# Moving the first eight expert-row gathers and their dot products earlier, shared among Pool, ACT and DVE under the last query-projection groups

A Trainium2 kernel in raw Bass, reviewed for correctness before it was run.

## The reference

~~~python
import math
import jax, jax.numpy as jnp
from jax import lax
import numpy as np
D_MODEL = 2048
BATCH = 1
SEQ = 256
DEPTH = 1
CHUNK = 64
Q_BLOCK = 128
FOX_HEADS = 8
FOX_HEAD_DIM = 128
FOX_WIDTH = FOX_HEADS * FOX_HEAD_DIM
HG_HEADS = 8
HG_KEY_DIM = 128
HG_VAL_DIM = 128
HG_KW = HG_HEADS * HG_KEY_DIM
HG_VW = HG_HEADS * HG_VAL_DIM
PEER_HEADS = 8
PEER_NKEYS = 128
PEER_EXPERTS = PEER_NKEYS * PEER_NKEYS
PEER_DKEY = 256
PEER_HALF = PEER_DKEY // 2
PEER_TOPK = 16
PEER_TOK_BLOCK = 128
EPS = 1e-6
SPLIT_SIZES = (FOX_WIDTH, FOX_WIDTH, FOX_WIDTH, FOX_HEADS,
               HG_KW, HG_KW, HG_VW, HG_VW,
               D_MODEL, D_MODEL)
N_IN = sum(SPLIT_SIZES)
kernel_name = "fox_hgrn2_peer_gated_hybrid"
def rms_norm(x, g):
    xf = x.astype(jnp.float32)
    y = xf * lax.rsqrt(jnp.mean(xf * xf, axis=-1, keepdims=True) + EPS)
    return (y * g.astype(jnp.float32)).astype(x.dtype)
def split_cols(z):
    idx = np.cumsum(np.array(SPLIT_SIZES))[:-1].tolist()
    return jnp.split(z, idx, axis=-1)
def forgetting_attention(q, k, v, log_f):
    B, S, H, Dh = q.shape
    c = jnp.cumsum(log_f, axis=1)
    cT = c.transpose(0, 2, 1)
    nb = S // Q_BLOCK
    qb = q.reshape(B, nb, Q_BLOCK, H, Dh).transpose(1, 0, 2, 3, 4)
    cb = cT.reshape(B, H, nb, Q_BLOCK).transpose(2, 0, 1, 3)
    kpos = jnp.arange(S)
    scale = Dh ** -0.5
    def block(args):
        i, qi, ci = args
        s = jnp.einsum('bqhd,bkhd->bhqk', qi, k,
                       preferred_element_type=jnp.float32) * scale
        bias = ci[..., :, None] - cT[..., None, :]
        qpos = i * Q_BLOCK + jnp.arange(Q_BLOCK)
        mask = kpos[None, :] <= qpos[:, None]
        logits = jnp.where(mask, s + bias, -jnp.inf)
        p = jax.nn.softmax(logits, axis=-1)
        return jnp.einsum('bhqk,bkhd->bqhd', p.astype(v.dtype), v)
    out = lax.map(block, (jnp.arange(nb), qb, cb))
    return out.transpose(1, 0, 2, 3, 4).reshape(B, S, H, Dh)
def hgrn2_recurrence(q, k, v, log_f):
    B, S, H, K = q.shape
    V = v.shape[-1]
    nc = S // CHUNK
    def to_chunks(a):
        return a.reshape(B, nc, CHUNK, H, a.shape[-1]).transpose(1, 0, 3, 2, 4)
    qc, kc, vc, gc = to_chunks(q), to_chunks(k), to_chunks(v), to_chunks(log_f)
    causal = jnp.tril(jnp.ones((CHUNK, CHUNK), dtype=bool))
    def step(state, inp):
        qt, kt, vt, gt = inp
        b = jnp.cumsum(gt, axis=2)
        diff = b[:, :, :, None, :] - b[:, :, None, :, :]
        decay = jnp.exp(jnp.where(causal[None, None, :, :, None], diff, -jnp.inf))
        attn = jnp.einsum('bhtk,bhsk,bhtsk->bhts', qt, kt, decay)
        o = (jnp.einsum('bhts,bhsv->bhtv', attn, vt)
             + jnp.einsum('bhtk,bhkv->bhtv', qt * jnp.exp(b), state))
        b_last = b[:, :, -1:, :]
        new_state = (jnp.exp(b_last[:, :, 0, :])[..., None] * state
                     + jnp.einsum('bhsk,bhsv->bhkv', kt * jnp.exp(b_last - b), vt))
        return new_state, o
    s0 = jnp.zeros((B, H, K, V), jnp.float32)
    _, o = lax.scan(step, s0, (qc, kc, vc, gc))
    return o.transpose(1, 0, 3, 2, 4).reshape(B, S, H, V)
def peer_layer(x, wq, keys, U, Vt):
    B, S, D = x.shape
    T = B * S
    xt = x.reshape(T, D)
    q = (xt @ wq).reshape(T, PEER_HEADS, 2, PEER_HALF)
    scores = jnp.einsum('thcd,hcnd->thcn', q, keys,
                        preferred_element_type=jnp.float32)
    s_top, i_top = lax.top_k(scores, PEER_TOPK)
    cand = s_top[:, :, 0, :, None] + s_top[:, :, 1, None, :]
    cand_idx = i_top[:, :, 0, :, None] * PEER_NKEYS + i_top[:, :, 1, None, :]
    best, pos = lax.top_k(cand.reshape(T, PEER_HEADS, PEER_TOPK * PEER_TOPK), PEER_TOPK)
    idx = jnp.take_along_axis(
        cand_idx.reshape(T, PEER_HEADS, PEER_TOPK * PEER_TOPK), pos, axis=-1)
    gate = jax.nn.softmax(best, axis=-1).astype(x.dtype)
    nb = T // PEER_TOK_BLOCK
    def blk(args):
        xb, ib, gb = args
        u = U[ib]
        hid = jax.nn.gelu(jnp.einsum('td,thkd->thk', xb, u))
        v = Vt[ib]
        return jnp.einsum('thk,thkd->td', gb * hid, v)
    out = lax.map(blk, (xt.reshape(nb, PEER_TOK_BLOCK, D),
                        idx.reshape(nb, PEER_TOK_BLOCK, PEER_HEADS, PEER_TOPK),
                        gate.reshape(nb, PEER_TOK_BLOCK, PEER_HEADS, PEER_TOPK)))
    return out.reshape(B, S, D)
def setup_inputs(seed: int = 0) -> dict:
    key = jax.random.key(seed)
    ks = jax.random.split(key, 16)
    f32 = jnp.float32
    nrm = lambda k, shape, s: (jax.random.normal(k, shape, f32) * s)
    return {
        "x": nrm(ks[0], (BATCH, SEQ, D_MODEL), 1.0),
        "norm1_g": 1.0 + nrm(ks[1], (DEPTH, D_MODEL), 0.02),
        "w_in": nrm(ks[2], (DEPTH, D_MODEL, N_IN), D_MODEL ** -0.5),
        "fox_f_bias": 2.0 + nrm(ks[3], (DEPTH, FOX_HEADS), 0.1),
        "hg_lb_logits": nrm(ks[4], (DEPTH + 1, HG_KW), 0.1),
        "hg_norm_g": 1.0 + nrm(ks[5], (DEPTH, HG_VW), 0.02),
        "w_a_up": nrm(ks[6], (DEPTH, FOX_WIDTH, D_MODEL), FOX_WIDTH ** -0.5),
        "w_b_up": nrm(ks[7], (DEPTH, HG_VW, D_MODEL), HG_VW ** -0.5),
        "w_o": nrm(ks[8], (DEPTH, D_MODEL, D_MODEL), D_MODEL ** -0.5),
        "norm2_g": 1.0 + nrm(ks[9], (DEPTH, D_MODEL), 0.02),
        "peer_wq": nrm(ks[10], (DEPTH, D_MODEL, PEER_HEADS * PEER_DKEY), D_MODEL ** -0.5),
        "peer_keys": nrm(ks[11], (DEPTH, PEER_HEADS, 2, PEER_NKEYS, PEER_HALF), PEER_HALF ** -0.5),
        "peer_u": nrm(ks[12], (DEPTH, PEER_EXPERTS, D_MODEL), D_MODEL ** -0.5),
        "peer_v": nrm(ks[13], (DEPTH, PEER_EXPERTS, D_MODEL), (PEER_HEADS * PEER_TOPK) ** -0.5),
        "norm_f_g": 1.0 + nrm(ks[14], (D_MODEL,), 0.02),
    }
def reference(x, norm1_g, w_in, fox_f_bias, hg_lb_logits, hg_norm_g, w_a_up, w_b_up,
              w_o, norm2_g, peer_wq, peer_keys, peer_u, peer_v, norm_f_g):
    B, S, D = x.shape
    lb_all = jnp.cumsum(jax.nn.softmax(hg_lb_logits.astype(jnp.float32), axis=0), axis=0)
    for l in range(DEPTH):
        h = rms_norm(x, norm1_g[l])
        z = h @ w_in[l]
        fq, fk, fv, ff, hq, hf, hi, hgate, ga, gb = split_cols(z)
        log_fa = jax.nn.log_sigmoid(ff.astype(jnp.float32) + fox_f_bias[l].astype(jnp.float32))
        shp = (B, S, FOX_HEADS, FOX_HEAD_DIM)
        ya = forgetting_attention(fq.reshape(shp), fk.reshape(shp), fv.reshape(shp), log_fa)
        ya = ya.reshape(B, S, FOX_WIDTH) @ w_a_up[l]
        lb = lb_all[l]
        f_gate = lb + (1.0 - lb) * jax.nn.sigmoid(hf.astype(jnp.float32))
        log_fb = jnp.log(f_gate).reshape(B, S, HG_HEADS, HG_KEY_DIM)
        k_in = (1.0 - f_gate).reshape(B, S, HG_HEADS, HG_KEY_DIM)
        q_in = jax.nn.silu(hq.astype(jnp.float32)).reshape(B, S, HG_HEADS, HG_KEY_DIM)
        v_in = hi.astype(jnp.float32).reshape(B, S, HG_HEADS, HG_VAL_DIM)
        ob = hgrn2_recurrence(q_in, k_in, v_in, log_fb)
        ob = ob * lax.rsqrt(jnp.mean(ob * ob, axis=-1, keepdims=True) + EPS)
        ob = ob.reshape(B, S, HG_VW) * hg_norm_g[l].astype(jnp.float32)
        ob = (ob * jax.nn.silu(hgate.astype(jnp.float32))).astype(x.dtype)
        yb = ob @ w_b_up[l]
        merged = jax.nn.sigmoid(ga) * ya + jax.nn.sigmoid(gb) * yb
        x = x + merged @ w_o[l]
        h2 = rms_norm(x, norm2_g[l])
        x = x + peer_layer(h2, peer_wq[l], peer_keys[l], peer_u[l], peer_v[l])
    return rms_norm(x, norm_f_g)
_drawn_inputs = setup_inputs
def setup_inputs(seed=0):
    import zlib
    import numpy as np
    out = dict(_drawn_inputs(seed))
    spreads = {}
    factors = {'norm1_g': 4.518,
     'fox_f_bias': 3.882,
     'hg_lb_logits': 8.0,
     'hg_norm_g': 21.357,
     'norm2_g': 64.0,
     'norm_f_g': 7.763}
    for name, (base, spread) in spreads.items():
        noise = np.random.default_rng([zlib.crc32(name.encode()), seed]).standard_normal(out[name].shape)
        drawn = base * np.exp(spread * noise) if base else spread * noise
        out[name] = __import__('jax').numpy.asarray(drawn.astype(out[name].dtype))
    for name, factor in factors.items():
        out[name] = (out[name] * factor).astype(out[name].dtype)
    return out
~~~

## The kernel before

This version passed the check below.

Parts that the change does not touch are left out, as marked.

~~~python
import numpy as np
import concourse.bass as bass
from concourse import mybir
from contextlib import ExitStack
P = 128
S = 256
NT = S // P
D = 2048
KD = D // P
H = 8
HW = H * P
GW = 512
FB = GW // P
CH = 64
EPS = 1e-6
TOPK = 16
NSEL = H * TOPK
SCALE = float(P) ** -0.5
COL_FQ, COL_FV, COL_FF = 0, 2 * HW, 3 * HW
COL_HQ = COL_FF + H
COL_HI = COL_HQ + 2 * HW
COL_GA = COL_HI + 2 * HW
COL_GB = COL_GA + D
G_HQF, G_HIG, G_FQK, G_FV, G_GA, G_AUP, G_GB, G_WO, G_WQ, G_END = 0, 4, 8, 12, 14, 18, 22, 30, 34, 38
UK = 4
def units_of(g):
    narrow = G_AUP <= g < G_GB or (G_GB <= g < G_WO and (g - G_GB) % 2)
    return (HW if narrow else D) // P // UK
UNIT0 = [sum(units_of(i) for i in range(g)) for g in range(G_END + 1)]
LEVELS = 8
MASKED = LEVELS - 1
SLOTS = 8
GATHERS = NT * NSEL
FOUR = 4
FIRST_FROM = 72
GROUPS = GATHERS // FOUR
ROW_AT = (24, 152, 32, 40, 48, 56, 64, 72, 80, 88)
LAST_TEN = 124
SC = 4
CW = 704
DW = D - CW
VHALF = (slice(0, 768), slice(768, DW))
YHALF = (slice(CW, CW + DW // 2), slice(CW + DW // 2, D))
VPIECES = (((0, 512), (512, 768)), ((768, 1024), (1024, DW)))
VBANKS = ((0, 512), (512, 1024), (1024, DW))
BLOCKS = P
BATCHES = P // SC
CRING = 5
WIDE_FROM = 14 * CRING
RAWS = 3
WHOLE_FROM = 32
PIECES = 4
SPREAD_FROM, SPREAD_TWICE = 35, 57
IJ_GROUP = 45
ACT_WEIGHTS = SPREAD_TWICE - SPREAD_FROM
AHEAD_FROM = 47
PLACES = 16
RING = 8
NEG = -1.0e30
TANH_A, TANH_B = 0.7978845608028654, 0.044715
def scratch_uses():
    uses = [("vectors", 0)] + [(f"h{n}", n % 2) for n in range(4)]
    for lv in range(MASKED):
        uses += [(f"level{lv}a", 0), (f"level{lv}b", 1)]
    uses += [("across", 0), ("forget", 1), ("diagonala", 0), ("diagonalb", 1),
             ("cumulative", 0), ("o1", 1), ("qk0", 0), ("o0", 1)]
    for pair in range(4):
        uses += [(f"pT{pair}", 1)] + [(f"qk{pair + 1}", 0)] * (pair < 3) + [(f"pv{pair}", 1)]
    uses += [("ob1", 0), ("ob0", 1)]
    uses += [(f"keys{n}", n) for n in range(2)]
    uses += [(f"merged{n}", n % 2) for n in range(4)]
    uses += [(f"h2{n}", n % 2) for n in range(4)]
    uses += [(f"score{n}", n % 2) for n in range(4)]
    return uses
USES = scratch_uses()
def half_of(name):
    return dict(USES)[name]
def use_number(name):
    half, count = half_of(name), 0
    for other, h in USES:
        count += h == half
        if other == name:
            return count
def on_pool(q):
    return q % FOUR == FOUR - 1 and FOUR <= q < GATHERS - 1
def buffer_of(q):
    if q < FOUR:
        return q
    if q < LAST_TEN:
        return (q - FOUR) % len(ROW_AT)
    return 2 + (q - LAST_TEN) % SLOTS
def uses_before(q, j):
    return sum(buffer_of(p) == j for p in range(q))
def spread(g):
    twice = 2 * max(0, g - SPREAD_TWICE)
    first = max(0, min(g, SPREAD_TWICE) - SPREAD_FROM) + twice
    return range(min(BATCHES, first), min(BATCHES, first + (g >= SPREAD_FROM) + (g >= SPREAD_TWICE)))
def parts(g):
    first = 3 + g + (g + 3) // 4
    return range(min(56, first), min(56, first + 1 + (g % 4 == 0)))
def maker(n):
    return "act" if n < 12 or n % RING == 3 and n >= PLACES else "pool"
def place(n):
    return n if n < PLACES else n % RING
def last_in_place(n):
    return n - PLACES if n < PLACES + RING else n - RING
def start_at(s):
    return s % CRING if s < WIDE_FROM else (s - WIDE_FROM) % (2 * CRING)
def starts_before(s):
    return [p for p in range(s) if start_at(p) == start_at(s)]
def halves(a, size):
    blocks = a.rearrange("p (n u h) -> p n u h", u=2, h=size // 2)
    return blocks[:, :, 0, :], blocks[:, :, 1, :]
class Chain:
    def __init__(self, engine, sem):
# ... lines 116 to 125 left out
def build(nc, x, norm1_g, w_in, fox_f_bias, hg_lb_logits, hg_norm_g, w_a_up, w_b_up, w_o, norm2_g,
          peer_wq, peer_keys, peer_u, v_gather, v_dense, norm_f_g, out):
    fp32, u32, f32r = mybir.dt.float32, mybir.dt.uint32, mybir.dt.float32r
    ALU, ACT, AX = mybir.AluOpType, mybir.ActivationFunctionType, mybir.AxisListType
# ... lines 130 to 140 left out
    with ctx:
        def sb(name, shape, dt=fp32):
            return ctx.enter_context(nc.sbuf_tensor(name, shape, dt))
        def sem(name):
            return ctx.enter_context(nc.semaphore(name))
# ... lines 146 to 158 left out
        KB = 256
        arena_at = (nc.sbuf_base + 31) // 32 * 32
        sb("arena", [P, 202 * KB])
        def at(name, kib, shape, dt=fp32):
            return nc.alloc_sbuf_tensor_at(name, [P, *shape], dt, offset=arena_at + int(kib * 1024))
        X = at("X", 0, [NT, D])
        hT_hi = at("hT_hi", 16, [KD, S], f32r)
# ... lines 166 to 168 left out
        w_lo = at("w_lo", 80, [2, UK, GW], f32r)
        slots = [at(f"slots{j}", kib, [D]) for j, kib in enumerate(ROW_AT)]
        scores = [at("scores0", 16, [16, P]), at("scores1", 160, [16, P])]
        Z1 = at("Z1", 96, [16 * S])
# ... lines 173 to 198 left out
        def carve(name, *shape, dt=fp32):
            lo, room[0] = room[0], room[0] + int(np.prod(shape)) * 4
            assert room[0] <= 16 * 1024
            return nc.alloc_sbuf_tensor_at(name, [P, *shape], dt, offset=arena_at + 96 * 1024 + lo)
        hid_sum = fox_mask[:, :].rearrange("p (t k) -> p t k", t=NT)
        weight, gate, hid = carve("weight", NT, NSEL), carve("gate", NSEL), carve("hid", 2, NSEL)
        ijT, gateT = carve("ijT", NT, 2, P), carve("gateT", NT, P)
        hot_a, hot_b = carve("hot_a", 2, SC, P), carve("hot_b", 2, SC, P)
# ... lines 207 to 209 left out
        def spare(name, *shape, dt=fp32):
            lo, spot[0] = spot[0], spot[0] + int(np.prod(shape)) * 4
            assert spot[0] <= 12 * 1024
            return nc.alloc_sbuf_tensor_at(name, [P, *shape], dt, offset=arena_at + 184 * 1024 + lo)
        topv, topf, topi = spare("topv", 16, TOPK), spare("topf", 16, TOPK), spare("topi", 16, TOPK, dt=u32)
        best = spare("best", NT, NSEL)
        expert = at("expert", 200, [NT, NSEL], u32)
        bpos, bposf, rest = spare("bpos", 3, NSEL, dt=u32), spare("bposf", 3, NSEL), spare("rest", 2 * P)
        ij = spare("ij", NT, 2, NSEL)
# ... lines 219 to 243 left out
        acc = ctx.enter_context(nc.psum_tensor("acc", [P, 2, 2 * GW], fp32))
        scr = ctx.enter_context(nc.psum_tensor("scr", [P, 2, 2 * GW], fp32))
# ... lines 246 to 298 left out
        def _(sp):
# ... lines 300 to 308 left out
            def load_loop(g0, groups, src, col0):
                n = units_of(g0)
                with sp.Fori(0, groups) as i:
                    for m in range(n):
                        load(src, ds(col0 + i * GW, GW), m, UNIT0[g0] + m + i * n)
# ... lines 314 to 322 left out
            load_loop(G_AUP, 4, w_a_d, 0)
            with sp.Fori(0, 4) as i:
                for m in range(units_of(G_GB)):
                    load(w_in_d, ds(COL_GB + i * GW, GW), m, UNIT0[G_GB] + m + 6 * i)
                for m in range(units_of(G_GB + 1)):
                    load(w_b_d, ds(i * GW, GW), m, UNIT0[G_GB + 1] + m + 6 * i)
            load_loop(G_WO, 4, w_o_d, 0)
            load_loop(G_WQ, 4, wq_d, 0)
            def load_v(n):
                sp.dma_start(v_raw[n % RAWS][:, :], v_dense[:, n, :]).then_inc(v_landed[n % RAWS], 16)
# ... lines 333 to 350 left out
        def _(pool):
# ... lines 352 to 396 left out
                           ).then_inc(hg_gain_in, 16)
            pool.wait_ge(ya_split, 2)
            pool.dma_start(keys_sb, keys_d).then_inc(keys_in, 16)
            pool.wait_ge(merged_split, 4)
            pool.dma_start(gain2, norm2_g.partition_broadcast(P).rearrange("q l f -> q (l f)")).then_inc(gain2_in, 16)
            def gather(q):
                t, k, j = q // NSEL, q % NSEL, buffer_of(q)
                if k % (2 * TOPK) == 0:
                    pool.wait_ge(expert_ready, q // (2 * TOPK) + 1)
                if q == 0:
                    pool.wait_ge(group_done, G_WQ)
                if q == 2 * FOUR:
                    pool.wait_ge(group_done, G_END)
                if uses_before(q, j):
                    pool.wait_ge(row_used[j], uses_before(q, j))
                pool.sem_inc(granted, 1)
                pool.indirect_dma_start(slots[j][:, :], None, u_rows,
                                        bass.IndirectOffsetOnAxis(ap=expert[:, t, k:k + 1], axis=0)
                                        ).then_inc(row_landed[j], 16)
            def product(q):
                j = buffer_of(q)
                pool.wait_ge(row_landed[j], 16 * (uses_before(q, j) + 1))
                g.tensor_tensor(slots[j][:, :], slots[j][:, :], N1[:, q // NSEL, :], ALU.mult).then_inc(product_ready, 1)
            pool.wait_ge(h2_ready, NT)
            for n in range(GROUPS):
                for q in range(FOUR * n, FOUR * n + FOUR):
                    gather(q)
                if on_pool(FOUR * n - 1):
                    product(FOUR * n - 1)
            pool.wait_ge(ij_ready, 2)
            for n in range(BATCHES):
                if maker(n) == "pool":
                    if n >= PLACES:
                        pool.wait_ge(hot_used, 2 + BATCHES + last_in_place(n) + 1)
                        pool.sem_inc(granted, 1)
                    elif n == 12:
                        pool.wait_ge(product_ready, sum(map(on_pool, range(GATHERS))))
                    for c in range(SC):
                        last = g.tensor_scalar(hot_a1[place(n)][:, c, :], iota_p, ijT[:, 1, 0, n * SC + c:n * SC + c + 1],
                                               None, ALU.is_equal)
                    last.then_inc(a_ready[1], 1)
            pool.wait_ge(h_used, 2)
            for s in range(NT * NSEL):
                if s == NSEL:
                    pool.wait_ge(v_used, 2 * P // PIECES)
                    pool.dma_start(gain_f[:, :], norm_f_g.rearrange("(l f) -> l f", l=1).partition_broadcast(P)
                                   .rearrange("q l f -> q (l f)")).then_inc(gain_f_in, 16)
                if s == CRING - 1:
                    pool.wait_ge(scattered, 2 + NT * P // SC)
                j, used = start_at(s), starts_before(s)
                if s == WIDE_FROM + CRING:
                    pool.wait_ge(e_ready, WHOLE_FROM // 2)
# ... lines 449 to 451 left out
                pool.indirect_dma_start(starts[j][:, :], None, v_gather[:, :],
                                        bass.IndirectOffsetOnAxis(ap=expert[:, s // NSEL, s % NSEL:s % NSEL + 1], axis=0)
                                        ).then_inc(start_landed[j], 16)
        @block.scalar
        def _(act):
            a = nc.scalar
            def hi(g, m, i=0, per=0):
                u = UNIT0[g] + m
                act.wait_ge(raw_landed[m % 2], (u // 2 + 1) * 16 + i * per * 8)
                if u >= 2 or per:
                    act.wait_ge(unit_done, u - 1 + i * per)
                a.activation(w_hi[:, m % 2, :, :], raw[:, m % 2, :, :], ACT.Copy).then_inc(hi_ready, 1)
            def group(g):
                for m in range(units_of(g)):
                    hi(g, m)
            act.wait_ge(x_in[1], 16)
            a.activation(N1[:, 1, :], X[:, 1, :], ACT.Square, accum_out=stat[:, 0, 1:2]).then_inc(squared, 1)
            act.wait_ge(mean_ready, 1)
            a.activation(stat[:, 2, 0:NT], stat[:, 1, 0:NT], ACT.Sqrt).then_inc(root_ready, 1)
            hi(0, 0)
            def split_hi(name, to, ready):
                half = half_of(name)
                act.wait_ge(scr_ready[half], use_number(name))
                a.activation(to, scr[:, half, :].rearrange("p (k s) -> p k s", k=to.shape[1]),
                             ACT.Copy).then_inc(ready, 1)
            split_hi("h0", hT_hi[:, 0:4, :], h_hi_ready)
            hi(0, 1)
# ... lines 479 to 485 left out
            act.wait_ge(small_in, 32)
            a.activation(wff_hi[:, :, :], wff[:, :, :], ACT.Copy).then_inc(wff_hi_ready, 1)
            for g in range(1, G_HIG):
                group(g)
            hi(G_HIG, 0)
            hi(G_HIG, 1)
# ... lines 492 to 501 left out
            hi(G_HIG + 1, 3)
            group(G_HIG + 2)
            group(G_HIG + 3)
            def decay(lv):
                act.wait_ge(diff_ready, lv + 1)
# ... lines 507 to 529 left out
            hi(G_FV, 3)
            group(G_FV + 1)
            def exps(pair):
                for n in range(4 * pair, 4 * pair + 4):
# ... lines 534 to 537 left out
                    a.activation(p, p, ACT.Exp, bias=fstat[:, 0, n:n + 1],
                                 accum_out=fstat[:, 1, n:n + 1]).then_inc(exp_ready, 1)
            def gate_a(n):
                act.wait_ge(group_done, G_GA + n + 1)
# ... lines 542 to 552 left out
            def hi_ya(n):
                act.wait_ge(ya_in, n + 1)
                a.activation(ya_hi[:, 4 * n:4 * n + 4, :], yaT[:, 4 * n:4 * n + 4, :], ACT.Copy).then_inc(ya_hi_ready, 1)
            hi_ya(0)
            hi(G_AUP, 0)
# ... lines 558 to 560 left out
            for n in range(1, 4):
                group(G_AUP + n)
                if n == 2:
                    act.wait_ge(mean_ready, 2)
# ... lines 565 to 571 left out
            for n in range(4):
                if n:
                    group(G_GB + 2 * n)
                group(G_GB + 2 * n + 1)
                act.wait_ge(group_done, G_GB + 2 * n + 1)
                act.wait_ge(gb_used, 1 + n)
# ... lines 578 to 590 left out
            def square_x(n):
                act.wait_ge(normed, 4 + n + 1)
                for t in range(NT):
                    done = 1 + NT * n + t
                    act.wait_ge(squared, done)
                    a.activation(squares[:, done % 4, :], X[:, t, n * GW:(n + 1) * GW], ACT.Square,
                                 accum_out=stat[:, 5, 4 * t + n:4 * t + n + 1]).then_inc(squared, 1)
            for n in range(4):
                g = G_WO + n + 1
                hi(g, 0)
                hi(g, 1)
                hi(g, 2)
                square_x(n)
                if n < 3:
                    hi(g, 3)
                split_hi(f"h2{n}", h2T_hi[:, 4 * n:4 * n + 4, :], h_hi_ready)
            hi(G_WQ, 3)
            act.wait_ge(mean_ready, 3)
            a.activation(stat[:, 2, 0:NT], stat[:, 1, 0:NT], ACT.Sqrt).then_inc(root_ready, 1)
            hi(G_WQ + 1, 0)
            hi(G_WQ + 1, 1)
            act.wait_ge(r_ready, 1)
            for t in range(NT):
                a.activation(N1[:, t, :], N1[:, t, :], ACT.Copy, scale=stat[:, 3, t:t + 1]).then_inc(h2_ready, 1)
            hi(G_WQ + 1, 2)
            hi(G_WQ + 1, 3)
            with act.Fori(0, 2) as i:
                for m in range(4):
                    hi(G_WQ + 2, m, i, 4)
            def rows_to_psum(t):
                act.wait_ge(h2_ready, NT)
                if t:
                    for q in range(NSEL - SLOTS, NSEL):
                        if not on_pool(q):
                            act.wait_ge(row_used[buffer_of(q)], uses_before(q + 1, buffer_of(q)))
                for half in range(2):
                    if t == 0:
                        act.wait_ge(acc_free[half], 1 + G_END // 2)
                    a.activation(acc[:, half, :], N1[:, t, half * 2 * GW:(half + 1) * 2 * GW], ACT.Copy
                                 ).then_inc(h2_rows, 1)
            def sum_product(q):
                act.wait_ge(product_ready, sum(map(on_pool, range(q + 1))))
                row = slots[buffer_of(q)][:, :]
                a.activation(row, row, ACT.Copy, accum_out=hid_sum[:, q // NSEL, q % NSEL:q % NSEL + 1]
                             ).then_inc(row_used[buffer_of(q)], 1)
            def weight_curves(t):
                act.wait_ge(shifted, t + 1)
                a.activation(gate[:, :], gate[:, :], ACT.Exp).then_inc(gate_exp, 1)
                act.wait_ge(tanh_in, t + 1)
                a.activation(hid[:, 0, :], hid[:, 0, :], ACT.Tanh).then_inc(tanh_ready, 1)
            def scatter_out(t, n):
                act.wait_ge(hot_used, 2 + t * BATCHES + n + 1)
                src = scatter_bank[n % 4 if t else n % 2].rearrange("p (s a) -> p s a", a=P)
                tokens = slice(n * SC, (n + 1) * SC)
                if t:
                    a.activation(weight_of1[:, :, tokens].rearrange("p a s -> p s a"), src, ACT.Copy
                                 ).then_inc(scattered, 1)
                    return
                for q in range(PIECES):
                    w = P // PIECES
                    to = weight_of[t][q][:, :, tokens].rearrange("p a s -> p s a")
                    last = a.activation(to, src[:, :, q * w:(q + 1) * w], ACT.Copy)
                last.then_inc(scattered, 1)
            def hot_first(t, n):
                if t == 0:
                    act.wait_ge(hot_used, 1 + n)
                elif n >= PLACES:
                    act.wait_ge(hot_used, 2 + BATCHES + last_in_place(n) + 1)
                elif n == RING:
                    act.wait_ge(h_used, 1)
                to = hot_a1[place(n)][:, :, :] if t else hot_a[:, n % 2, :, :]
                for c in range(SC):
                    last = a.activation(to[:, c, :], iota_p, ACT.Abs, scale=-1.0,
                                        bias=ijT[:, t, 0, n * SC + c:n * SC + c + 1])
                last.then_inc(a_dist, 1)
                made[0] += 1
                act.wait_ge(a_dist, made[0])
                last = a.activation(to, to, ACT.Relu, scale=-1.0, bias=1.0)
                if t == 0 and n < ACT_WEIGHTS:
                    last.then_inc(a_one, 1)
                    act.wait_ge(a_one, n + 1)
                    for c in range(SC):
                        last = a.activation(to[:, c, :], to[:, c, :], ACT.Copy,
                                            scale=gateT[:, 0, n * SC + c:n * SC + c + 1])
                last.then_inc(a_ready[2 if t else 0], 1)
            made = [0]
            rows_to_psum(0)
            for i in range(GROUPS):
                if i == GROUPS // 2 - 1:
                    rows_to_psum(1)
                if on_pool(FOUR * i + FOUR - 1):
                    sum_product(FOUR * i + FOUR - 1)
                if i == GROUPS // 2 + 1:
                    weight_curves(0)
                if i == SPREAD_FROM:
                    act.wait_ge(gateT_ready, 1)
                    hot_first(0, 0)
                for n in spread(i):
                    if n + 1 < BATCHES:
                        hot_first(0, n + 1)
                    scatter_out(0, n)
                if i == AHEAD_FROM:
                    act.wait_ge(ij_ready, 2)
                if AHEAD_FROM <= i < AHEAD_FROM + PLACES and maker(i - AHEAD_FROM) == "act":
                    hot_first(1, i - AHEAD_FROM)
            weight_curves(1)
            for n in range(BATCHES):
                if n + 6 < BATCHES and n + 6 >= PLACES and maker(n + 6) == "act":
                    hot_first(1, n + 6)
                scatter_out(1, n)
            act.wait_ge(scattered, 2 + NT * P // SC)
            def high_e(pair):
                if pair >= 2:
                    act.wait_ge(v_used, 4 * pair - 4)
                q, at0 = 2 * pair // (P // PIECES), 2 * pair % (P // PIECES)
                for t in range(NT):
                    last = a.activation(e_hi[:, pair % 2, t, :],
                                        weight_of[t][q][:, at0:at0 + 2, :].rearrange("p a s -> p (a s)"), ACT.Copy)
                last.then_inc(e_hi_ready, 1)
            def square_first(t):
                act.wait_ge(x_added, (t + 1) * NSEL)
                a.activation(y_first[:, t, :], X[:, t, 0:CW], ACT.Square, accum_out=stat[:, 5, t:t + 1]
                             ).then_inc(squared, 1)
            high_e(0)
            for n in range(BLOCKS):
                act.wait_ge(v_landed[n % RAWS], 16 * (n // RAWS + 1))
                if n >= 2:
                    act.wait_ge(v_used, 2 * (n - 2) + 2)
                a.activation(v_hi[:, n % 2, :], v_raw[n % RAWS][:, :], ACT.Copy).then_inc(v_hi_ready, 1)
                if n % 2 and n + 1 < BLOCKS:
                    high_e((n + 1) // 2)
                if n == FIRST_FROM:
# ... lines 723 to 727 left out
            for t in range(NT):
                act.wait_ge(y_summed, t + 1)
                a.activation(junk, X[:, t, CW:D], ACT.Square, accum_out=stat[:, 5, NT + t:NT + t + 1]
                             ).then_inc(squared, 1)
                act.wait_ge(squared, 1 + 5 * NT + t + 1)
            act.wait_ge(mean_ready, 4)
            a.activation(stat[:, 2, 0:NT], stat[:, 1, 0:NT], ACT.Sqrt).then_inc(root_ready, 1)
            for t in range(NT):
                act.wait_ge(first_gained, t + 1)
                act.wait_ge(r_ready, 2)
                a.activation(y_first[:, t, :], y_first[:, t, :], ACT.Copy, scale=stat[:, 3, t:t + 1]
                             ).then_inc(first_out, 1)
        @block.vector
        def _(dve):
# ... lines 742 to 752 left out
            def scratch(name):
                dve.wait_ge(scr_ready[half_of(name)], use_number(name))
                return half_of(name)
            def inverse_root(n, width, count):
                m, root, r, s = (stat[:, k, 0:n] for k in (1, 2, 3, 4))
# ... lines 758 to 777 left out
            link(v.scalar_tensor_tensor(out=N1[:, 0, :], in0=X[:, 0, :], scalar=1.0, in1=X[:, 0, :],
                                        op0=ALU.mult, op1=ALU.mult, accum_out=stat[:, 0, 0:1]))
            dve.wait_ge(squared, 1)
            inverse_root(NT, D, 1)
# ... lines 782 to 1107 left out
            for n in range(3):
# ... lines 1109 to 1114 left out
                lo_h(n, True)
            lo(G_WQ, 0)
            lo(G_WQ, 1)
            add_residual(3)
            lo(G_WQ, 2)
            lo_h(3, True)
            lo(G_WQ, 3)
            dve.wait_ge(squared, 1 + 4 * NT)
            link(v.tensor_reduce(stat[:, 0, 0:NT], stat[:, 5, 0:4 * NT].rearrange("p (t n) -> p t n", t=NT),
# ... lines 1124 to 1135 left out
            def select_part(t, pair, part):
                us, hs = slice(4 * pair, 4 * pair + 4), slice(2 * pair, 2 * pair + 2)
                ks = slice(2 * pair * TOPK, 2 * (pair + 1) * TOPK)
                tv = topv[:, us, :].rearrange("p (h c) k -> p h c k", c=2)
                if t or pair:
                    places, second, tops = iota16_ps, top_second, topf_ps
                    decoded, column, flat = bpos_ps, ij_ps, expert_ps
# ... lines 1143 to 1164 left out
                if part in (6, 7):
# ... lines 1166 to 1170 left out
                    link(v.tensor_tensor(hot4, hot4, tops[:, :, c, :].unsqueeze(2).to_broadcast([P, 2, TOPK, TOPK]),
                                         ALU.mult))
                    if c == 1 and column is not None:
                        link(v.tensor_reduce(column, hots, AX.X, ALU.add))
                        link(v.tensor_copy(ij[:, t, 1, ks], column))
# ... lines 1176 to 1185 left out
            def copy_q(n):
                copy_group(G_WQ + n, T2[:, D + n % 2 * 2 * GW:D + (n % 2 + 1) * 2 * GW])
                copied(G_WQ + n)
                dve.sem_inc(q_copied, 1)
            def copy_scores(n):
# ... lines 1191 to 1195 left out
                dve.sem_inc(scr_free[half], 1)
            def dot(q):
                t, k, j = q // NSEL, q % NSEL, buffer_of(q)
                row = N1[:, t, :]
                if q >= FOUR and k >= 2:
                    dve.wait_ge(h2_rows, 2 * t + 2)
                    row = acc[:, :, :].rearrange("p a n -> p (a n)")
                dve.wait_ge(row_landed[j], 16 * (uses_before(q, j) + 1))
                v.scalar_tensor_tensor(out=slots[j][:, :], in0=slots[j][:, :], scalar=1.0, in1=row,
                                       op0=ALU.mult, op1=ALU.mult, accum_out=hid_sum[:, t, k:k + 1]
                                       ).then_inc(row_used[j], 1)
            lo(G_WQ + 1, 0)
            copy_q(0)
            lo(G_WQ + 1, 1)
            copy_scores(0)
            select_part(0, 0, 0)
            lo(G_WQ + 1, 2)
            select_part(0, 0, 1)
            select_part(0, 0, 2)
            lo(G_WQ + 1, 3)
            select_part(0, 0, 3)
            select_part(0, 0, 4)
            lo(G_WQ + 2, 0)
            select_part(0, 0, 5)
            lo(G_WQ + 2, 1)
            copy_q(1)
            select_part(0, 0, 6)
            lo(G_WQ + 2, 2)
            select_part(0, 0, 7)
            copy_scores(1)
            lo(G_WQ + 2, 3)
            dve.wait_ge(h2_ready, NT)
            lo(G_WQ + 3, 0)
            dot(0)
            lo(G_WQ + 3, 1)
            copy_q(2)
            dot(1)
            lo(G_WQ + 3, 2)
            copy_scores(2)
            dot(2)
            lo(G_WQ + 3, 3)
            dot(3)
            copy_q(3)
            later_part(0)
            later_part(1)
            copy_scores(3)
            v.tensor_copy(iota_ps, iota_p)
            link(v.tensor_copy(iota16_ps, iota16[:, :]))
            later_part(2)
            def hot_second(t, n):
                dve.wait_ge(hot_used, max(2 + BATCHES, BATCHES + n) if t else 1 + n)
                to = hot_b1[n % 3] if t else hot_b[:, n % 2, :, :]
                if t == 0 and n < ACT_WEIGHTS:
                    v.tensor_tensor(to, iota_ps.unsqueeze(1).to_broadcast([P, SC, P]),
                                    ijT[:, 0, 1, n * SC:(n + 1) * SC].unsqueeze(2).to_broadcast([P, SC, P]),
                                    ALU.is_equal).then_inc(b_hot_ready, 1)
                    return
                for c in range(SC):
                    token = slice(n * SC + c, n * SC + c + 1)
                    last = v.tensor_scalar(to[:, c, :], iota_p if t else iota_ps, ijT[:, t, 1, token], gateT[:, t, token],
                                           ALU.is_equal, ALU.mult)
                last.then_inc(b_hot_ready, 1)
            def weights(t):
                for j in range(len(ROW_AT)):
                    dve.wait_ge(row_used[j], uses_before((t + 1) * NSEL, j))
                g3 = gate[:, :].rearrange("p (h k) -> p h k", h=H)
                b3 = best[:, t, :].rearrange("p (h k) -> p h k", h=H)
                v.tensor_tensor(g3, b3, b3[:, :, 0:1].to_broadcast([P, H, TOPK]), ALU.subtract).then_inc(shifted, 1)
                dve.wait_ge(gate_exp, t + 1)
                link(v.tensor_reduce(gsum[:, 0, :], g3, AX.X, ALU.add))
                link(v.reciprocal(gsum[:, 1, :], gsum[:, 0, :]))
                link(v.tensor_tensor(g3, g3, gsum[:, 1, :].unsqueeze(2).to_broadcast([P, H, TOPK]), ALU.mult))
                z, w = hid_sum[:, t, :], hid[:, 0, :]
                link(v.tensor_tensor(w, z, z, ALU.mult))
                link(v.tensor_scalar(w, w, TANH_A * TANH_B, TANH_A, ALU.mult, ALU.add))
                v.tensor_tensor(w, w, z, ALU.mult).then_inc(tanh_in, 1)
                dve.wait_ge(tanh_ready, t + 1)
                link(v.scalar_tensor_tensor(out=hid[:, 1, :], in0=w, scalar=1.0, in1=z, op0=ALU.add, op1=ALU.mult))
                v.scalar_tensor_tensor(out=weight[:, t, :], in0=hid[:, 1, :], scalar=0.5, in1=gate[:, :],
                                       op0=ALU.mult, op1=ALU.mult).then_inc(weight_ready, 1)
                dve.wait_ge(weight_ready, t + 1)
            def copy_ij(t):
                dve.wait_ge(ij_landed, t + 1)
                v.tensor_copy(ijT[:, t, :, :], scr[:, 0, 0:2 * P].rearrange("p (c s) -> p c s", c=2)
                              ).then_inc(ij_ready, 1)
                dve.wait_ge(ij_ready, t + 1)
            def copy_gate(t):
                dve.wait_ge(gate_landed, t + 1)
                v.tensor_copy(gateT[:, t, :], scr[:, 0, 0:P]).then_inc(gateT_ready, 1)
                dve.wait_ge(gateT_ready, t + 1)
            for i in range(GROUPS):
                for q in range(FOUR * i, FOUR * i + FOUR):
                    if q >= FOUR and not on_pool(q):
                        dot(q)
                    if q % FOUR == 1:
                        for n in parts(i):
                            later_part(n)
                if i == GROUPS // 2 - 1:
                    copy_ij(0)
                if i == GROUPS // 2 + 1:
                    weights(0)
                    dve.sem_inc(h_used, 1)
                if i == GROUPS // 2 + 2:
                    copy_gate(0)
                if i == IJ_GROUP:
                    copy_ij(1)
                for n in spread(i):
                    hot_second(0, n)
            weights(1)
            dve.sem_inc(h_used, 1)
            copy_gate(1)
            for n in range(BATCHES):
                hot_second(1, n)
            def low_e(pair):
                dve.wait_ge(e_hi_ready, pair + 1)
                q, at0 = 2 * pair // (P // PIECES), 2 * pair % (P // PIECES)
                for t in range(NT):
# ... lines 1313 to 1316 left out
            def add_start(s):
                t, k = s // NSEL, s % NSEL
                dve.wait_ge(start_landed[start_at(s)], 16 * (len(starts_before(s)) + 1))
                if s:
# ... lines 1321 to 1330 left out
            for n in range(BLOCKS):
# ... lines 1332 to 1339 left out
                else:
# ... lines 1341 to 1347 left out
                    add_start(2 * n + 1)
                if n % 2 and n + 1 < BLOCKS:
                    low_e((n + 1) // 2)
                if n == FIRST_FROM + 2:
                    gain_first(0)
            dve.wait_ge(x_added, NT * NSEL)
            gain_first(1)
            y = [acc[:, :, :].rearrange("p a n -> p (a n)"), scr[:, :, :].rearrange("p a n -> p (a n)")]
# ... lines 1356 to 1367 left out
        def _(pe):
            t_ = nc.tensor
            def enter(name):
                if use_number(name) > 1:
                    pe.wait_ge(scr_free[half_of(name)], use_number(name) - 1)
                return half_of(name)
            def done(name, last):
                last.then_inc(scr_ready[half_of(name)], 1)
            def transposed_unit(g, m, src, i=0, per=0):
# ... lines 1377 to 1381 left out
                for k in range(UK):
                    kk = m * UK + k
                    for f in range(FB):
                        to, cols = acc[:, g % 2, f * S:(f + 1) * S], slice(f * P, (f + 1) * P)
                        wh, wl = w_hi[:, m % 2, k, cols], w_lo[:, m % 2, k, cols]
                        last_k = end and k == UK - 1
                        t_.matmul(to, wh, hi_[:, kk, :], start=kk == 0 and f % 2 == 0, stop=False,
                                  skip_group_check=True)
                        t_.matmul(to, wh, lo_[:, kk, :], start=False, stop=False, skip_group_check=True)
                        last = t_.matmul(to, wl, hi_[:, kk, :], start=False, stop=last_k, skip_group_check=True)
                last.then_inc(unit_done, 1)
            def natural_unit(g, m, src, i=0, per=0):
# ... lines 1394 to 1398 left out
                for k in range(UK):
                    kk = m * UK + k
                    for t in range(NT):
# ... lines 1402 to 1404 left out
                        last = t_.matmul(to, lo_[:, kk, cols], w_hi[:, m % 2, k, :], start=False,
                                         stop=end and k == UK - 1)
                last.then_inc(unit_done, 1)
            def finish(g, i=0, per=0):
                pe.wait_ge(unit_done, UNIT0[g + 1] + i * per)
                pe.sem_inc(group_done, 1)
            def loop_two(g0, unit, src, split=None):
                n = units_of(g0)
                with pe.Fori(0, 2) as i:
                    for g in (g0, g0 + 1):
                        for m in range(n):
                            if split is not None:
                                pe.wait_ge(split, m + 1)
                            unit(g, m, src, i, 2 * n)
# ... lines 1419 to 1640 left out
            def scatter(t, n):
# ... lines 1642 to 1644 left out
                else:
                    by = maker(n)
                    pe.wait_ge(a_ready[("pool", "act").index(by) + 1], sum(maker(m) == by for m in range(n + 1)))
                pe.wait_ge(b_hot_ready, t * BATCHES + 1 + n)
                for c in range(SC):
# ... lines 1650 to 1689 left out
_INS = ["x", "norm1_g", "w_in", "fox_f_bias", "hg_lb_logits", "hg_norm_g", "w_a_up", "w_b_up", "w_o", "norm2_g",
        "peer_wq", "peer_keys", "peer_u", "v_gather", "v_dense", "norm_f_g"]
def kernel(**inputs):
# ... lines 1693 to 1701 left out
    for name in _INS:
        a = np.ascontiguousarray(laid[name])
        arrays[f"in_{name}"] = a
        args.append(nc.dram_tensor(f"in_{name}", a.shape, mybir.dt.from_np(a.dtype), kind="ExternalInput").ap())
    args.append(nc.dram_tensor("out_0", (1, S, D), mybir.dt.float32, kind="ExternalOutput").ap())
# ... lines 1707 to 1709 left out
~~~

## The change

The change starts work on the first eight gathered rows while the last `G_WQ` weight groups are still being split and multiplied. Rows 1, 3 and 5 are multiplied on Pool and summed on ACT, and DVE takes rows 0, 2, 4 and 6 between its `lo` steps, with row 7 left for the main loop. To interleave the sums, ACT's two-trip `Fori` over the last two groups is unrolled. More gathers are then in flight, and less dot-product work remains for the main loop.

~~~diff
--- before.py
+++ after.py
@@ -31,8 +31,9 @@
 MASKED = LEVELS - 1
 SLOTS = 8
 GATHERS = NT * NSEL
 FOUR = 4
+EARLY, EARLY_POOL = 8, (1, 3, 5)
 FIRST_FROM = 72
 GROUPS = GATHERS // FOUR
 ROW_AT = (24, 152, 32, 40, 48, 56, 64, 72, 80, 88)
 LAST_TEN = 124
@@ -81,9 +82,9 @@
         count += h == half
         if other == name:
             return count
 def on_pool(q):
-    return q % FOUR == FOUR - 1 and FOUR <= q < GATHERS - 1
+    return q in EARLY_POOL or q % FOUR == FOUR - 1 and EARLY <= q < GATHERS - 1
 def buffer_of(q):
     if q < FOUR:
         return q
     if q < LAST_TEN:
@@ -417,12 +418,21 @@
                 j = buffer_of(q)
                 pool.wait_ge(row_landed[j], 16 * (uses_before(q, j) + 1))
                 g.tensor_tensor(slots[j][:, :], slots[j][:, :], N1[:, q // NSEL, :], ALU.mult).then_inc(product_ready, 1)
             pool.wait_ge(h2_ready, NT)
-            for n in range(GROUPS):
+            for q in range(4):
+                gather(q)
+            product(1)
+            gather(4)
+            product(3)
+            gather(5)
+            gather(6)
+            product(5)
+            gather(7)
+            for n in range(EARLY // FOUR, GROUPS):
                 for q in range(FOUR * n, FOUR * n + FOUR):
                     gather(q)
-                if on_pool(FOUR * n - 1):
+                if FOUR * n > EARLY and on_pool(FOUR * n - 1):
                     product(FOUR * n - 1)
             pool.wait_ge(ij_ready, 2)
             for n in range(BATCHES):
                 if maker(n) == "pool":
@@ -613,11 +623,21 @@
             for t in range(NT):
                 a.activation(N1[:, t, :], N1[:, t, :], ACT.Copy, scale=stat[:, 3, t:t + 1]).then_inc(h2_ready, 1)
             hi(G_WQ + 1, 2)
             hi(G_WQ + 1, 3)
-            with act.Fori(0, 2) as i:
-                for m in range(4):
-                    hi(G_WQ + 2, m, i, 4)
+            group(G_WQ + 2)
+            def sum_product(q):
+                act.wait_ge(product_ready, sum(map(on_pool, range(q + 1))))
+                row = slots[buffer_of(q)][:, :]
+                a.activation(row, row, ACT.Copy, accum_out=hid_sum[:, q // NSEL, q % NSEL:q % NSEL + 1]
+                             ).then_inc(row_used[buffer_of(q)], 1)
+            hi(G_WQ + 3, 0)
+            sum_product(1)
+            hi(G_WQ + 3, 1)
+            sum_product(3)
+            hi(G_WQ + 3, 2)
+            hi(G_WQ + 3, 3)
+            sum_product(5)
             def rows_to_psum(t):
                 act.wait_ge(h2_ready, NT)
                 if t:
                     for q in range(NSEL - SLOTS, NSEL):
@@ -627,13 +647,8 @@
                     if t == 0:
                         act.wait_ge(acc_free[half], 1 + G_END // 2)
                     a.activation(acc[:, half, :], N1[:, t, half * 2 * GW:(half + 1) * 2 * GW], ACT.Copy
                                  ).then_inc(h2_rows, 1)
-            def sum_product(q):
-                act.wait_ge(product_ready, sum(map(on_pool, range(q + 1))))
-                row = slots[buffer_of(q)][:, :]
-                a.activation(row, row, ACT.Copy, accum_out=hid_sum[:, q // NSEL, q % NSEL:q % NSEL + 1]
-                             ).then_inc(row_used[buffer_of(q)], 1)
             def weight_curves(t):
                 act.wait_ge(shifted, t + 1)
                 a.activation(gate[:, :], gate[:, :], ACT.Exp).then_inc(gate_exp, 1)
                 act.wait_ge(tanh_in, t + 1)
@@ -677,9 +692,9 @@
             rows_to_psum(0)
             for i in range(GROUPS):
                 if i == GROUPS // 2 - 1:
                     rows_to_psum(1)
-                if on_pool(FOUR * i + FOUR - 1):
+                if FOUR * i >= EARLY and on_pool(FOUR * i + FOUR - 1):
                     sum_product(FOUR * i + FOUR - 1)
                 if i == GROUPS // 2 + 1:
                     weight_curves(0)
                 if i == SPREAD_FROM:
@@ -1228,14 +1243,14 @@
             lo(G_WQ + 3, 0)
             dot(0)
             lo(G_WQ + 3, 1)
             copy_q(2)
-            dot(1)
+            dot(2)
             lo(G_WQ + 3, 2)
             copy_scores(2)
-            dot(2)
+            dot(4)
             lo(G_WQ + 3, 3)
-            dot(3)
+            dot(6)
             copy_q(3)
             later_part(0)
             later_part(1)
             copy_scores(3)
@@ -1284,9 +1299,9 @@
                 v.tensor_copy(gateT[:, t, :], scr[:, 0, 0:P]).then_inc(gateT_ready, 1)
                 dve.wait_ge(gateT_ready, t + 1)
             for i in range(GROUPS):
                 for q in range(FOUR * i, FOUR * i + FOUR):
-                    if q >= FOUR and not on_pool(q):
+                    if q == EARLY - 1 or q >= EARLY and not on_pool(q):
                         dot(q)
                     if q % FOUR == 1:
                         for n in parts(i):
                             later_part(n)
~~~

## The check

The check is the build for the chip, then a run in the instruction-level simulator with its race detector on. The run must end, and the outputs must be finite and agree with the reference within bounds. The ways it can end:

A. it passes
B. a data race: two accesses to the same memory (SBUF, PSUM or DRAM) that nothing orders, a PSUM bank conflict among them
C. a semaphore race: a wait that different increments can meet, or an increment or clear that is not ordered with a wait and can change what the wait sees
D. deadlock or hang: instructions wait on each other for ever, whether the build finds the cycle, the simulator stops, or the run times out
E. NaN or inf turns up in an output or on the way
F. wrong values: finite, but they differ from the reference by more than the check allows
G. a read of memory that was never written or still holds another tile's data, or an access out of bounds
H. the build refuses the kernel: no space, an operand or instruction that the hardware rules do not allow, or a check of the builder such as low-precision accumulation
I. the chip stops the program with an error

## The review, before the run

**Unrolled ACT splits: safe.** In the loop, trip 1 waited for `(u // 2 + 1) * 16 + 32` on `raw_landed` and `u - 1 + 4` on `unit_done`. `hi(G_WQ + 3, m)` has `u` larger by 4, which gives the same two numbers.

**`product_ready`: safe.** `on_pool` now holds for 1, 3, 5 and 11, 15, …, 251, which is 3 + 61 = 64. Pool issues the products in that order: three explicit ones, then `product(4n-1)` for n = 3..63. `sum_product(1)`, `(3)`, `(5)` and `(11)` wait for 1, 2, 3 and 4. The `n == 12` wait computes 64, which is reached.

**Each row consumed once: safe.** DVE takes 0, 2, 4 and 6 early, then 7 through `q == EARLY - 1`. From 8 on it takes every row that is not on Pool. ACT's main loop skips groups 0 and 1 through `FOUR * i >= EARLY`.

**Slot reuse: safe.**
- Rows 4 to 7 reuse buffers 0 to 3. Each gather waits for `row_used[j]` to reach 1, from `dot(0)`, `sum_product(1)`, `dot(2)` and `sum_product(3)`.
- Buffer 3 is released by ACT and then by DVE. `dot(7)` needs the second landing, which needs the first release, so the two increments are ordered.
- Row 8 still waits for `group_done` at `G_END` before writing over the weight buffers.

**Pool against ACT and DVE up to `dot(2)`: no cycle.** `product(1)` needs only its gather and `h2_ready`. `gather(4)` needs `dot(0)`, which needs `hi(G_WQ + 3, 0)`, already issued. `sum_product(3)` needs `product(3)`, which follows `gather(4)`. `gather(6)` needs `dot(2)`.

**`dot(4)` and `dot(6)` at their new place: a cycle.** The body of `dot` is unchanged:

`if q >= FOUR and k >= 2:`
`dve.wait_ge(h2_rows, 2 * t + 2)`
`row = acc[:, :, :]...`

For q = 4, t = 0 and k = 4, so the branch is taken. DVE waits for `h2_rows >= 2` and would read the row from PSUM `acc`. Before the change, only q = 0..3 ran this early and they read `N1`. The first q >= 4 came in the main loop, after `copy_q(3)`.

`h2_rows` is incremented only by `rows_to_psum`. On ACT, `rows_to_psum(0)` follows `sum_product(5)`, and for each half it executes `act.wait_ge(acc_free[half], 1 + G_END // 2)`, which is 20. Group `G_WQ + 3` is number 37 and uses `acc[:, 1]`. Its copy out is `copy_q(3)`, so half 1 cannot reach 20 before that copy. If it could, ACT would overwrite an open accumulation.

On DVE the order is now `copy_scores(2)`, `dot(4)`, `lo(G_WQ + 3, 3)`, `dot(6)`, `copy_q(3)`. The state then settles as follows:
- DVE sits in `dot(4)` with `h2_rows` at most 1. Half 0 may be filled after `copy_q(2)`.
- ACT gets through `sum_product(5)`, because `gather(5)`, `gather(6)` and `product(5)` need only `sum_product(1)` and `dot(2)`. It then stops on `acc_free[1]`.
- PE cannot run the fourth unit of group 37, since `lo(G_WQ + 3, 3)` is behind `dot(4)`. `group_done` therefore never reaches 38.
- Pool issues `gather(7)` and stops at row 8 on `group_done`.

No other engine can supply the missing increment. `EARLY` was introduced in `on_pool` and in three loops, but the guard in `dot` still says `FOUR`. Moving the branch to `q >= EARLY` would let rows 4 and 6 read `N1`, which is valid because DVE has already waited for `h2_ready`.

**Numerics and layout: nothing new.** Shapes and `hid_sum` columns are unchanged, and the new split of rows uses operations that were already there.

The place that deserves the least trust is the `q >= FOUR` guard in `dot` against the early calls.

Chances: A 3%, B 1%, C 1%, D 93%, E 0%, F 1%, G 0%, H 1%, I 0%.

Forecast: D

## The result

The version deadlocked.

~~~text
DeadlockException: Deadlock detected!
simulate(): machine quiescent with 52 timeline(s) still parked — deadlock:
  core 0 I-1084: parked on SemWait { wait: SyncWait { sync_type: semaphore, id: 110, ant_name: Some("group_done"), wait_mode: sem_ge_imm, wait_value: Some(38), wait_reg: None }, receive_overhead_ns: 8 }
  core 0 I-14500: parked on DeviceAcquire { device: Engine { engine: PE, component: WAIT_STAGE }, role: OTHER, parts: DeviceParts { mask: 65535, mode: 0 } }
  core 0 I-14500: parked on SemWait { wait: SyncWait { sync_type: semaphore, id: 108, ant_name: Some("lo_ready"), wait_mode: sem_ge_imm, wait_value: Some(136), wait_reg: None }, receive_overhead_ns: 29 }
  core 0 I-14501: parked on DeviceAcquire { device: Engine { engine: PE, component: WAIT_STAGE }, role: OTHER, parts: DeviceParts { mask: 65535, mode: 0 } }
  core 0 I-14502: parked on DeviceAcquire { device: Engine { engine: PE, component: WAIT_STAGE }, role: OTHER, parts: DeviceParts { mask: 65535, mode: 0 } }
  core 0 I-14503: parked on DeviceAcquire { device: Engine { engine: PE, component: WAIT_STAGE }, role: OTHER, parts: DeviceParts { mask: 65535, mode: 0 } }
  core 0 I-14504: parked on DeviceAcquire { device: Engine { engine: PE, component: WAIT_STAGE }, role: OTHER, parts: DeviceParts { mask: 65535, mode: 0 } }
  core 0 I-14505: parked on DeviceAcquire { device: Engine { engine: PE, component: WAIT_STAGE }, role: OTHER, parts: DeviceParts { mask: 65535, mode: 0 } }
  core 0 I-14506: parked on DeviceAcquire { device: Engine { engine: PE, component: WAIT_STAGE }, role: OTHER, parts: DeviceParts { mask: 65535, mode: 0 } }
  core 0 I-14507: parked on DeviceAcquire { device: Engine { engine: PE, component: WAIT_STAGE }, role: OTHER, parts: DeviceParts { mask: 65535, mode: 0 } }
  core 0 I-14515: parked on DeviceAcquire { device: Engine { engine: PE, component: WAIT_STAGE }, role: OTHER, parts: DeviceP
~~~

## The repair

A later version passed the same check. Against the failing version:

~~~diff
--- before.py
+++ after.py
@@ -1206,19 +1206,19 @@
                 half = scratch(f"score{n}")
                 for t in range(NT):
                     link(v.tensor_scalar(scores[t][:, 4 * n:4 * n + 4, :],
                                          scr[:, half, t * GW:(t + 1) * GW].rearrange("p (u n) -> p u n", n=P),
                                          stat[:, 3, t:t + 1], None, ALU.mult))
                 dve.sem_inc(scr_free[half], 1)
             def dot(q):
                 t, k, j = q // NSEL, q % NSEL, buffer_of(q)
                 row = N1[:, t, :]
-                if q >= FOUR and k >= 2:
+                if q >= EARLY and k >= 2:
                     dve.wait_ge(h2_rows, 2 * t + 2)
                     row = acc[:, :, :].rearrange("p a n -> p (a n)")
                 dve.wait_ge(row_landed[j], 16 * (uses_before(q, j) + 1))
                 v.scalar_tensor_tensor(out=slots[j][:, :], in0=slots[j][:, :], scalar=1.0, in1=row,
                                        op0=ALU.mult, op1=ALU.mult, accum_out=hid_sum[:, t, k:k + 1]
                                        ).then_inc(row_used[j], 1)
             lo(G_WQ + 1, 0)
             copy_q(0)
             lo(G_WQ + 1, 1)
~~~

## Why

**The lines.** The change moves rows 4 and 6 forward on DVE with `dot(4)` and `dot(6)`, but `dot` keeps its old guard:

`if q >= FOUR and k >= 2:`
`dve.wait_ge(h2_rows, 2 * t + 2)`

For q = 4, t is 0 and k is 4, so DVE waits for `h2_rows` to reach 2 before reading the row from `acc`. For q = 6 the result is the same. Before the change only rows 0 to 3 were called this early, and the guard kept those on `N1`.

**Code order.**
- DVE: `copy_q(2)`, `dot(2)`, `lo(G_WQ + 3, 2)`, `copy_scores(2)`, `dot(4)`, `lo(G_WQ + 3, 3)`, `dot(6)`, `copy_q(3)`.
- ACT: `hi(G_WQ + 3, 3)`, `sum_product(5)`, then `rows_to_psum(0)`. For each half this waits on `act.wait_ge(acc_free[half], 1 + G_END // 2)`, which is 20, and then adds 1 to `h2_rows`.
- PE: the last unit of group 37, which needs its low part from DVE.

**Who waits for whom.** DVE in `dot(4)` waits for two `h2_rows` increments from ACT. ACT can fill half 0 after `copy_q(2)`. For half 1 it waits on `acc_free[1]`, because group 37 accumulates in `acc[:, g % 2]` and `copy_q(3)` is what frees that half. `copy_q(3)` stands behind `dot(4)` on DVE, so the ring closes. PE is caught as well, because `lo(G_WQ + 3, 3)` also stands behind `dot(4)`.

**The message.** The unit counts are 18 × 4 = 72, then 4 × 2 = 8, then 4 × (4 + 2) = 24, then 8 × 4 = 32, which total 136. PE is parked on `lo_ready` with `wait_value: Some(136)`, that is, on the very last low part. This matches DVE standing before `lo(G_WQ + 3, 3)`. The body of `lo` is left out, so one increment per unit is inferred from that match.

The other line is parked on `group_done` at 38, which is `G_END`. This is the value that Pool's `gather(8)` waits for through `if q == 2 * FOUR:`. The engine of that instruction is not named, so the pairing is likely rather than shown.

**The repair.** The only changed line is `if q >= EARLY and k >= 2:`. Rows 4, 6 and 7 now read `N1[:, t, :]`, and the first wait on `h2_rows` comes with row 8 in the main loop, after `copy_q(3)`. This cures the fault, since it removes the edge from DVE to `h2_rows` that closed the ring. Reading `N1` is ordered by `dve.wait_ge(h2_ready, NT)`, which comes before `dot(0)`, and the repaired version passed with the race detector on.

Everything else in the change stays in the version that passed: the unrolled `group(G_WQ + 2)`, the explicit gathers and products on Pool, the three early `sum_product` calls and the new `on_pool`. None of it was at fault.

**Not settled.** The printed message is cut off before any line for `h2_rows` or `acc_free`, so the waits of DVE and ACT are derived from code. The lines that raise `acc_free` are left out. That half 1 reaches 20 only at `copy_q(3)` rests on the bank use and on the one-line repair.

## On a chip

Yes, the chip would hang too: the ring consists of semaphore waits in the in-order instruction streams of DVE and ACT, so it does not depend on the simulator's checks. The Trainium skill, "Debugging Trainium Hangs", names an unsatisfiable set of semaphore waits as a cause of kernel hangs, and says such an execute ends as `NRT_TIMEOUT` or status 1204. No chip run is shown.

## The review in hindsight

The review was right in both cause and letter. The deciding step was to evaluate the unchanged guard for the newly moved row: "For q = 4, t = 0 and k = 4, so the branch is taken." It then looked for the producer of `h2_rows` on ACT, found the wait on `acc_free` in front of it, and placed `copy_q(3)` behind `dot(4)` on DVE.

Its description of the settled state agrees with the message. It had PE held before the fourth unit of group 37, which fits `lo_ready` at 136, and Pool held at row 8 on `group_done`, which fits the wait for 38. The guard it proposed, `q >= EARLY`, is the line the repair changed.

The closing of the other suspicions also held. The slot releases, the `product_ready` count of 64 and the unrolled ACT waits all remain in the version that passed. No real flaw is visible; that only `copy_q(3)` frees half 1 was taken from bank use, since the counting lines are left out.

## What to carry to other kernels

When calls to a helper are moved earlier in an engine's stream, evaluate every condition inside the helper for the new arguments, even if its body is not in the diff. For each wait that then becomes live, find its producer and check that nothing the producer needs stands behind the moved call on the same engine. When a new constant takes over part of an old one's role, search for every remaining use of the old one and decide each separately: here `FOUR` had to stay in some places and become `EARLY` in `dot`.
